# A change to a kernel

A Trainium2 kernel in raw Bass. Each change is traced through the code before it is run; then its result is given, and at the end why.

## The inputs

From the reference program:

~~~python
D_MODEL = 1024
BATCH = 1
SEQ = 512
DEPTH = 4
DEC_BATCH = 8
DEC_SEQ = 8
PAST_LEN = 1024
PAGE_SIZE = 128
N_MIXERS = 3
N_GMLP_LAYERS = (DEPTH + 2) // 3
N_CONV_LAYERS = (DEPTH + 1) // 3
N_MLA_LAYERS = DEPTH // 3
ALPHA = (2.0 * DEPTH) ** 0.25
BETA = (8.0 * DEPTH) ** -0.25
LN_EPS = 1e-5
RMS_EPS = 1e-6
GMLP_DIM = 2 * D_MODEL
GMLP_GROUPS = 8
GMLP_CHUNK = 128
CONV_WIDTH = 31
MLA_HEADS = 8
MLA_Q_RANK = 384
MLA_KV_RANK = 256
MLA_NOPE = 128
MLA_ROPE = 64
MLA_V = 128
ROPE_THETA = 10000.0
Q_BLOCK = 128
MLA_SCALE = (MLA_NOPE + MLA_ROPE) ** -0.5
FFN_DIM = ((8 * D_MODEL + 3 * 256 - 1) // (3 * 256)) * 256
kernel_name = 'hybrid_gmlp_conformer_mla_adaln_deepnorm_step'
~~~

The reference program's inputs, by name, type and shape:

~~~text
x_prompt: float32 [1, 512, 1024]
x_sample: float32 [8, 8, 1024]
cache_ckv: float32 [1, 80, 128, 256]
cache_krope: float32 [1, 80, 128, 64]
state_conv: float32 [1, 8, 30, 1024]
page_table: int32 [8, 8]
c_prompt: float32 [1, 1024]
c_sample: float32 [8, 1024]
ada_w: float32 [4, 1024, 6144]
ada_b: float32 [4, 6144]
ln_mix_g: float32 [4, 1024]
ln_mix_b: float32 [4, 1024]
ln_ffn_g: float32 [4, 1024]
ln_ffn_b: float32 [4, 1024]
ffn_w_gate: float32 [4, 1024, 2816]
ffn_w_up: float32 [4, 1024, 2816]
ffn_w_down: float32 [4, 2816, 1024]
gmlp_w_in: float32 [2, 1024, 4096]
gmlp_ln_g: float32 [2, 2048]
gmlp_ln_b: float32 [2, 2048]
gmlp_w_s: float32 [2, 8, 128, 128]
gmlp_b_s: float32 [2, 8, 128]
gmlp_w_out: float32 [2, 2048, 1024]
conv_w_pw1: float32 [1, 1024, 2048]
conv_b_pw1: float32 [1, 2048]
conv_w_dw: float32 [1, 31, 1024]
conv_b_dw: float32 [1, 1024]
conv_ln_g: float32 [1, 1024]
conv_ln_b: float32 [1, 1024]
conv_w_pw2: float32 [1, 1024, 1024]
conv_b_pw2: float32 [1, 1024]
mla_w_down: float32 [1, 1024, 704]
mla_g_q: float32 [1, 384]
mla_g_kv: float32 [1, 256]
mla_w_uq: float32 [1, 384, 1536]
mla_w_uk: float32 [1, 256, 8, 128]
mla_w_uv: float32 [1, 256, 8, 128]
mla_w_o: float32 [1, 1024, 1024]
~~~

## The kernel

This version passes the check below. Parts that the changes do not touch are left out, as marked.

~~~python
from contextlib import ExitStack
import numpy as np
import concourse.bass as bass
from concourse import mybir
F32 = mybir.dt.float32
F32R = mybir.dt.float32r
I32 = mybir.dt.int32
ACT = mybir.ActivationFunctionType
ALU = mybir.AluOpType
AX = mybir.AxisListType
P = 128
D = 1024
KT = D // P
SEQ = 512
DEC_B, DEC_T = 8, 8
NS = DEC_B * DEC_T
TOK = SEQ + NS
HALF = TOK // 2
HP = SEQ - HALF
TT = 5
DEPTH = 4
NC = 1 + DEC_B
ADA_M = 6 * KT
FFN = 2816
GDIM = 2048
GROUPS = 8
# ... lines 27 to 39 left out
UNIT = 1024
SLOTS, BANKS = 5, 4
# ... lines 42 to 50 left out
RING_T = 4
# ... lines 52 to 57 left out
    def up(self, k=1):
        self.n += k
        return self.n
# ... lines 61 to 64 left out
def half_cols(h):
    return slice(h * HALF, (h + 1) * HALF)
def trunk(nc, A, O):
    ctx = ExitStack()
    with ctx:
        def sem(name):
            return ctx.enter_context(nc.semaphore(name))
        top = [-(-nc.sbuf_base // 64) * 64]
        def at(name, shape, dt, offset):
            return nc.alloc_sbuf_tensor_at(name, shape, dt, offset=offset)
        def size(shape):
            n = 4
            for s in shape[1:]:
                n *= s
            return -(-n // 64) * 64
        def sb(name, shape, dt=F32):
            t = at(name, shape, dt, top[0])
            top[0] += size(shape)
            return t
        def region(nbytes):
            start = top[0]
            top[0] += nbytes
            return start
        class Place:
            def __init__(self, start, nbytes, tag):
                self.at, self.end, self.tag = start, start + nbytes, tag
            def __call__(self, name, shape, dt=F32):
                t = at(name, shape, dt, self.at)
                self.at += size(shape)
                assert self.at <= self.end, (self.tag, name, self.at - self.end)
                return t
        ident = sb("ident", [P, P])
        ones = sb("ones", [P, P])
        xa = sb("xa", [P, KT, TOK])
        par = sb("par", [P, C_END])
        cs = sb("cs", [P, RING_T, KT, NC])
        cb = sb("cb", [P, RING_T, KT, NC])
        ag = sb("ag", [P, 2 * DEPTH + 1, KT])
        ab = sb("ab", [P, 2 * DEPTH + 1, KT])
# ... lines 104 to 112 stand in the diff
        w_lo = sb("w_lo", [P, SLOTS, UNIT], F32R)
        w_raw = at("w_raw", [P, SLOTS, UNIT], F32, top[0] - size([P, SLOTS, UNIT]))
        HB = 2 * KT * TOK * 4
        h_at = region(HB)
        h_hi = at("h_hi", [P, KT, TOK], F32R, h_at)
        h_lo = at("h_lo", [P, KT, TOK], F32R, h_at + HB // 2)
        a_at = region(HB)
        a_hi = at("a_hi", [P, KT, TOK], F32R, a_at)
        a_lo = at("a_lo", [P, KT, TOK], F32R, a_at + HB // 2)
        LNB = 4 * TOK * 8
        ln_at = region(LNB)
# ... lines 124 to 134 left out
        sq = at("sq", [P, KT, TOK], F32, h_at + HB // 2)
        s_at = top[0]
        SB = nc.sbuf_usable_end - s_at
        HFB = 2 * 4 * HALF * 4
        hf_at = s_at + (SB - HFB) // 64 * 64
        hf = at("hf", [P, 2, 4, HALF], F32, hf_at)
        sp0 = Place(s_at, SB, "setup")
        x_in = sp0("x_in", [P, TT, D])
        stage = sp0("stage", [P, 4, P])
        sp1 = Place(s_at, SB, "gmlp")
        v_sb = sp1("v_sb", [P, TT, GDIM])
        wsT = sp1("wsT", [P, GROUPS, P])
# ... lines 147 to 155 stand in the diff
        ws_raw = ga("ws_raw", [P, GROUPS, P])
        wss_raw = ga("wss_raw", [NS, GROUPS, P])
        tril = ga("tril", [P, P])
        ada_w0 = ga("ada_w0", [P, ADA0, 2048])
        bst = ga("bst", [P, TT, GROUPS, 6])
        sp2 = Place(s_at, SB, "conv")
        full = sp2("full", [P, 2, FULL])
        yc = sp2("yc", [P, KT, TOK])
        stT = sp2("stT", [P, KT, DEC_B * CTX])
        snew = sp2("snew", [P, 2, NS])
        wdT = sp2("wdT", [P, KT, CW])
        st = sp2("st", [NS + CTX, D])
# ... lines 168 to 224 left out
        pb = ctx.enter_context(nc.psum_tensor("pb", [P, 8, 512], F32))
# ... lines 226 to 234 left out
        acc_ready = sem("acc_ready")
        acc_free = sem("acc_free")
        aux_ready = sem("aux_ready")
        aux_free = sem("aux_free")
# ... lines 239 to 248 left out
        a_ready = sem("a_ready")
# ... lines 250 to 255 left out
        yc_ready = sem("yc_ready")
        var_ready = sem("var_ready")
        std_ready = sem("std_ready")
        sg_ready = sem("sg_ready")
        v_ready = sem("v_ready")
        ws_in = sem("ws_in")
# ... lines 262 to 267 stand in the diff
        full_ready = sem("full_ready")
        wd_ready = sem("wd_ready")
        diag_free = sem("diag_free")
        diag_ready = sem("diag_ready")
        st_ready = sem("st_ready")
        d_ready = sem("d_ready")
# ... lines 274 to 294 left out
        def one(t, m, cols=slice(None)):
            return t[:, m, cols]
        def per_row(t, e, m):
            r = t[:, e % RING_T, m, :]
            return r[:, 0:1], r[:, 1:NC].unsqueeze(2).to_broadcast([P, DEC_B, DEC_T])
        def bt(ap):
            return ap.rearrange("p (b t) -> p b t", b=DEC_B)
# ... lines 302 to 322 left out
        plan = Plan()
# ... lines 324 to 327 left out
        def plan_down_norm(w, k0, kt, by_half=False):
# ... lines 329 to 434 left out
        def _(sp):
# ... lines 436 to 445 left out
            for name in ("conv_b_pw1", "conv_b_dw", "conv_ln_g", "conv_ln_b", "conv_b_pw2", "c_prompt", "c_sample"):
                src = A[name].rearrange("l (m c) -> (l m) c", c=P)
# ... lines 448 to 451 left out
            for dst, src in loads:
                sp.dma_start(dst, src).then_inc(const_in, 16)
            U = Tally()
            def load_to(end):
                while U.n < end:
                    u = U.n
                    s = u % SLOTS
                    if u >= SLOTS:
                        sp.wait_ge(acc_ready, plan.freed[u - SLOTS])
                    at_ = 0
                    for src in plan.srcs[u]:
                        words = src.shape[1] * src.shape[2]
                        sp.dma_start(w_raw[:, s, at_:at_ + words].rearrange("p (k n) -> p k n", k=src.shape[1]), src
                                     ).then_inc(raw_full[s], 16)
                        at_ += words
                    U.up()
# ... lines 468 to 478 left out
            def ffn(l):
                if l + 1 < DEPTH:
# ... lines 481 to 484 left out
                    for n, (first, count) in enumerate(GU):
# ... lines 486 to 488 left out
                        if n < 2:
                            load_to(plan.mark[l, "d", n])
                            ada_to(l + 1, ada_used_by(n + 1, first + count - 1) + ADA_LEAD)
                load_to(plan.mark[l, "end"])
            ada_to(0, KT)
            a_n = Tally()
            for l in range(DEPTH):
                j, t = l // 3, 2 * l
                if l % 3 == 0:
                    for gg in range(GROUPS):
                        load_to(plan.mark[l, "v", gg])
                        if l == 0:
                            ada_to(0, KT + sum(ADA_V[:gg]) + ADA0)
# ... lines 502 to 508 stand in the diff
                                             .partition_broadcast(P)).then_inc(gb_full[g % 2], 16)
                            sp.dma_start(bsb[:, g % 2, :], A["gmlp_b_s"][j, g:g + 1, :]
                                         .broadcast_to([P, P])).then_inc(gb_full[g % 2], 16)
                            a_n.up(4)
                elif l % 3 == 1:
                    a_n.up(16)
                else:
                    load_to(plan.mark[l, "q"])
# ... lines 517 to 535 left out
                    sp.wait_ge(nm_ready, 4 * HEADS + DEC_B // 2)
# ... lines 537 to 549 left out
            for n in range(2):
                sp.wait_ge(vo_done[n], VOUTS * 16 + 16)
            sp.wait_ge(kv_out, 64)
        @block.gpsimd
        def _(pool):
            DG = Tally()
            def split_to(end):
                while U.n < end:
# ... lines 558 to 562 left out
                    nc.gpsimd.tensor_tensor(w_lo[:, s, 0:w], w_raw[:, s, 0:w], w_hi[:, s, 0:w].bitcast(F32),
                                            ALU.subtract).then_inc(split_full, 1)
                    U.up()
            U = Tally()
# ... lines 567 to 607 left out
        def _(pe):
            pe.sem_inc(diag_free, 2)
            U, G, X, AR, PR, AT, AB = [Tally() for _ in range(7)]
            def take_units(k):
                pe.wait_ge(split_full, U.n + k)
                slots = [(U.n + n) % SLOTS for n in range(k)]
                U.up(k)
                return slots
            def mm(out, lhsT, rhs, start, stop):
                return nc.tensor.matmul(out, lhsT, rhs, start=start, stop=stop)
# ... lines 618 to 639 left out
            def acc_bank():
                pe.wait_ge(acc_free, G.n + 1)
                return G.n % BANKS
            def aux_bank():
                pe.wait_ge(aux_free, X.n + 1)
                return BANKS + X.n % BANKS
            def product(out, ks, w_at, m_hi, m_lo, w_moves=False):
                n = len(ks)
                for q, k in enumerate(ks):
                    s, cols = w_at(k)
# ... lines 650 to 655 left out
            def half_product(slot, kt, h, act, waits=None, a_waits=None):
                b = acc_bank()
                hi, lo = act
                if waits is not None or a_waits is not None:
                    for k in range(kt):
                        if k % 4 == 0 and a_waits is None:
                            pe.wait_ge(h_ready, 4 * waits + 2 * h + k // 4 + 1)
                        elif k % 4 == 0:
                            pe.wait_ge(a_ready, 8 + a_waits + 8 * h + k + 4)
                        for e, (w, a) in enumerate(((w_hi, hi), (w_hi, lo), (w_lo, hi))):
                            last = mm(pb[:, b, 0:HALF], w[:, slot, k * P:(k + 1) * P], a[:, k, half_cols(h)],
                                      k == 0 and e == 0, k == kt - 1 and e == 2)
                else:
                    last = product(pb[:, b, 0:HALF], range(kt), lambda k: (slot, slice(k * P, (k + 1) * P)),
                                   lambda k: hi[:, k, half_cols(h)], lambda k: lo[:, k, half_cols(h)])
                last.then_inc(acc_ready, 1)
                G.up()
            def transposes(parts):
                b = aux_bank()
                for n, (c0, src) in enumerate(parts):
                    rows, cols = src.shape
# ... lines 677 to 686 stand in the diff
            def two_banks(t, h):
                banks = []
                for _ in range(2):
                    banks.append(aux_bank())
                    X.up()
                stat_banks[t, h] = banks
                return [pb[:, b, 0:HALF] for b in banks]
            def second_stats():
                mean_p, sq_p = two_banks(NT.n, 1)
                cols = half_cols(1)
# ... lines 697 to 700 left out
                mm(mean_p, ones[:], part[:, 0, 1, cols], False, True).then_inc(mean_ready, 1)
                mm(sq_p, ones[:], part[:, 1, 1, cols], False, True).then_inc(aux_ready, 1)
# ... lines 703 to 706 left out
            def first_four(t, h, step, units=None):
                for part_ in range(2):
                    pe.wait_ge(h_ready, 4 * t + 2 * h + part_ + 1)
                    for i in range(4):
                        if part_ == 0:
                            if units is not None and i % 2 == 0:
                                units(i // 2)
                            pe.wait_ge(acc_free, G.n + i + 1)
                        for k in range(4 * part_, 4 * part_ + 4):
                            last = step(i, k, (G.n + i) % BANKS)
                        if part_:
                            last.then_inc(acc_ready, 1)
# ... lines 719 to 741 left out
            def conv_stats(h):
                mean_p, sq_p = two_banks("conv", h)
                cols = half_cols(h)
# ... lines 745 to 751 left out
            def down_norm(kt, turn=False, by_half=False):
                slots = []
                for m in range(4):
                    slots += take_units(1)
                    if by_half:
                        half_product(slots[m], kt, 0, (a_hi, a_lo), a_waits=AR.n - 16)
                        continue
                    for h in range(2):
                        pe.wait_ge(a_ready, 8 + AR.n - 1 + h)
                        half_product(slots[m], kt, h, (a_hi, a_lo))
                    if turn and m == 1:
                        ada_turn()
                if by_half:
                    for s in slots:
                        half_product(s, kt, 1, (a_hi, a_lo), a_waits=AR.n - 16)
                slots = []
                for m in range(4):
                    slots += take_units(1)
                    half_product(slots[m], kt, 0, (a_hi, a_lo))
                mean_p, sq_p = two_banks(NT.n, 0)
                cols = half_cols(0)
                pe.wait_ge(part_ready, PT.n + 1)
                mm(mean_p, ones[:], part[:, 0, 0, cols], True, False)
                mm(sq_p, ones[:], part[:, 1, 0, cols], True, False)
                b = acc_bank()
                for k in range(kt):
                    for e, (w, a) in enumerate(((w_hi, a_hi), (w_hi, a_lo), (w_lo, a_hi))):
                        last = mm(pb[:, b, 0:HALF], w[:, slots[0], k * P:(k + 1) * P], a[:, k, half_cols(1)],
                                  k == 0 and e == 0, k == kt - 1 and e == 2)
                    if k == kt // 2 - 1:
                        pe.wait_ge(part_ready, PT.n + 3)
                        mm(mean_p, ones[:], part[:, 0, 1, cols], False, False)
                        pe.wait_ge(y_ready, YR.n + 4)
                        mm(mean_p, ones[:], xa[:, 7, cols], False, True).then_inc(mean_ready, 1)
                        mm(sq_p, ones[:], part[:, 1, 1, cols], False, False)
                        pe.wait_ge(sq_ready, SQ.n + 4)
                        mm(sq_p, ones[:], sq[:, 7, cols], False, True).then_inc(aux_ready, 1)
                last.then_inc(acc_ready, 1)
                G.up()
                for m in range(1, 4):
                    half_product(slots[m], kt, 1, (a_hi, a_lo))
            def gate_up(first, count, wait_h, fresh, more):
# ... lines 794 to 798 left out
                for m in range(2 * fresh, count):
                    s_a, s_b = take_units(2)
                    for h in range(2):
                        for s in (s_a, s_b):
                            half_product(s, KT, h, (h_hi, h_lo))
# ... lines 804 to 806 left out
            for n, rows in enumerate((P, DEPTH * ADA_M - P, P, C_END - C_PW1)):
                transposes([(0, stage[0:rows, n, :])])
            for tt in range(TT):
                rows = P if tt < 4 else NS
                for q in range(2):
                    transposes([(i * P, x_in[0:rows, tt, (4 * q + i) * P:(4 * q + i + 1) * P]) for i in range(4)])
# ... lines 813 to 818 stand in the diff
                for h in range(2):
                    first_tokens(t, h, slots, (256, 256))
                for n, (gg, tt) in enumerate(first_order(GROUPS)):
                    if n < 8:
                        if l == 0 and (gg, tt) == (0, TT - 1):
                            ada_pairs(ADA_V[0])
                        continue
                    if gg not in slots:
                        slots[gg] = take_units(2)
                    b = acc_bank()
                    product(pb[:, b, 0:256], range(KT),
                            lambda k: (slots[gg][k // 4], slice(k % 4 * 256, k % 4 * 256 + 256)),
                            lambda k: h_hi[:, k, token_tile(tt)], lambda k: h_lo[:, k, token_tile(tt)],
                            w_moves=True).then_inc(acc_ready, 1)
# ... lines 833 to 866 stand in the diff
                t = 2 * l
                def state_turns():
                    pe.wait_ge(st_in_full, 48)
                    transposes([(k * CW, wd_in[:, k * P:(k + 1) * P]) for k in range(KT)])
                    for k in range(KT):
                        transposes([(n * 4 * CTX, st_in[:, n, k * P:(k + 1) * P]) for n in range(2)])
# ... lines 873 to 876 left out
                for m in range(KT):
# ... lines 878 to 888 left out
                    last.then_inc(aux_ready, 1)
# ... lines 890 to 897 left out
            def tok_major(chunk, tt, kts, hi, lo):
                slots, slot_of, n = chunk
                b = acc_bank()
                product(pb[:, b, 0:n], range(kts),
                        lambda k: (slots[slot_of(k)[0]], slice(slot_of(k)[1] * n, (slot_of(k)[1] + 1) * n)),
                        lambda k: hi[:, k, token_tile(tt)], lambda k: lo[:, k, token_tile(tt)],
                        w_moves=True).then_inc(acc_ready, 1)
                G.up()
            def mla(l):
# ... lines 907 to 921 left out
                for k in range(6):
                    def src(tt):
# ... lines 924 to 1081 left out
            for tt in range(TT):
                pe.wait_ge(xa_ready, 16 * 2 * DEPTH + (8 if tt < 2 else 16))
                cols = slice(tt * P, min((tt + 1) * P, TOK))
# ... lines 1085 to 1092 left out
        def _(act):
            fn = nc.scalar.activation
            G, Q, SV, VNA, KA = Tally(), Tally(), Tally(), Tally(), Tally()
# ... lines 1096 to 1103 left out
            def down_norm():
                square(0, 4, 0)
                square(0, 4, 1)
                square(4, 7, 0)
                square(7, 8, 0)
                G.up(16)
# ... lines 1110 to 1115 left out
            def apply(t, early, loads=None):
                for h in range(2):
# ... lines 1118 to 1122 left out
                    for g in range(2):
# ... lines 1124 to 1126 left out
                        for i in range(4):
# ... lines 1128 to 1130 left out
                            for dst in (hf[:, g, i, 0:w], h_hi[:, m, h * HALF:h * HALF + w]):
                                last = fn(dst, xa[:, m, h * HALF:h * HALF + w], ACT.Identity,
                                          scale=cs[:, t % RING_T, m, 0:1], bias=cb[:, t % RING_T, m, 0:1])
# ... lines 1134 to 1140 left out
            def residuals(t):
                act.wait_ge(h_ready, 4 * (t + 1))
                for h in range(2):
                    for m in range(KT):
                        fn(xa[:, m, half_cols(h)], xa[:, m, half_cols(h)], ACT.Identity,
                           scale=ag[:, t, m:m + 1], bias=ab[:, t, m:m + 1]).then_inc(xa_ready, 1)
            def final():
                t = 2 * DEPTH
                for h in range(2):
                    deviation(t, h)
                    for m in range(KT):
                        if m % 2 == 0:
                            act.wait_ge(n_ready, 8 * t + 4 * h + m // 2 + 1)
                        fn(xa[:, m, half_cols(h)], xa[:, m, half_cols(h)], ACT.Identity,
                           scale=ag[:, t, m:m + 1], bias=ab[:, t, m:m + 1]).then_inc(xa_ready, 1)
                    if h == 0:
                        square(4, 8, 1)
            def gate(q, b, func, **kw):
                act.wait_ge(acc_free, G.n - 2 + BANKS)
                act.wait_ge(acc_ready, G.n + 1)
                fn(sg[:, q, :], pb[:, b, 0:HALF], func, **kw).then_inc(sg_ready, 1)
# ... lines 1162 to 1173 left out
            def conv_gate(m, q):
                act.wait_ge(acc_free, G.n - 2 + BANKS)
                act.wait_ge(acc_ready, G.n + 2)
                fn(sg[:, q, :], pb[:, (G.n + 1) % BANKS, 0:HALF], ACT.Sigmoid, bias=one1(par, m, C_PW1 + KT)
                   ).then_inc(sg_ready, 1)
                G.up(2)
            def gmlp_v(gg, tt):
                act.wait_ge(acc_ready, G.n + 1)
                fn(v_sb[:, tt, gg * 256:(gg + 1) * 256], pb[:, G.n % BANKS, 0:256], ACT.Gelu).then_inc(v_ready, 1)
# ... lines 1183 to 1186 left out
            def gmlp(l):
                j, ws = l // 3, A["gmlp_w_s"][l // 3]
                act.wait_ge(ws_zero, j + 1)
                act.dma_start(ws_raw[:], ws.rearrange("g t s -> t g s")).then_inc(ws_in, 16)
                act.dma_start(tril[:], A["c_tril"]).then_inc(ws_in, 16)
                for b in range(DEC_B):
                    act.dma_start(wss_raw[8 * b:8 * b + 8, :, NS + 8 * b:NS + 8 * b + 8],
                                  ws[:, 0:8, 0:8].rearrange("g t s -> t g s")).then_inc(ws_in, 16)
                for n, (gg, tt) in enumerate(first_order(GROUPS)):
                    if n == 10:
                        residuals(2 * l)
                    if n >= 4:
# ... lines 1199 to 1220 stand in the diff
                for n in range(2):
                    act.dma_start(st_in[:, n, :], st[n * 4 * CTX:(n + 1) * 4 * CTX]).then_inc(st_in_full, 16)
                act.dma_start(wd_in[:], A["conv_w_dw"][0]).then_inc(st_in_full, 16)
                act.dma_start(O["new_conv_sample"][0, :, 0:CTX - DEC_T, :],
                              A["state_conv"][0, :, DEC_T:, :]).then_inc(out_done, 16)
            def conv_first():
                for m in range(2):
                    conv_gate(m, m)
            def conv(l):
                conv_first()
                residuals(2 * l)
                for m in range(KT):
# ... lines 1233 to 1235 left out
                    fn(sqy[:, m % 2, :], yc[:, m, :], ACT.Square).then_inc(ysq_ready, 1)
# ... lines 1237 to 1240 left out
                act.dma_start(O["new_conv_prompt"][0, 0], st_p).then_inc(out_done, 16)
                act.dma_start(O["new_conv_sample"][0, :, CTX - DEC_T:, :], st_s).then_inc(out_done, 16)
                for h in range(2):
                    deviation("conv", h)
                for h in range(2):
                    for g in range(2):
                        n = 2 * h + g
                        act.wait_ge(yn_ready, n + 1)
                        if n >= 2:
                            act.wait_ge(a_ready, KA.n + 8 + 4 * (n - 1))
                        for i in range(4):
                            m = 4 * g + i
                            last = fn(hf[:, g, i, :], yc[:, m, half_cols(h)], ACT.Silu,
                                      scale=par[:, C_CG + m:C_CG + m + 1], bias=par[:, C_CB + m:C_CB + m + 1])
# ... lines 1255 to 1265 left out
            def mla(l):
# ... lines 1267 to 1306 left out
                for p in range(DEC_B // 2):
                    act.wait_ge(nm_ready, NA + p + 1)
                    for q in range(3):
                        k0, k1 = (q * 512, (q + 1) * 512) if q < 2 else (PAST, PAST + P)
                        fn(sp_[:, k0:k1], pb[:, score_banks[p][q], 0:k1 - k0], ACT.Exp, scale=SCALE,
                           bias=satt[:, 0:1], accum_out=satt[:, 1 + q:2 + q])
# ... lines 1313 to 1334 left out
        def _(dve):
            v = nc.vector
            G, X, XR, SG = Tally(), Tally(), Tally(), Tally()
            ST, SQ, GB = Tally(), Tally(), [Tally(), Tally()]
            def aux():
                dve.wait_ge(aux_ready, XR.up())
                b = BANKS + X.n % BANKS
                X.up()
                return b
            def split(hi, lo, src):
                v.tensor_copy(hi, src)
                dve.drain()
                return v.tensor_tensor(lo, src, hi.bitcast(F32), ALU.subtract)
# ... lines 1348 to 1371 left out
            AG, AC, PR = Tally(), Tally(), Tally()
# ... lines 1373 to 1377 left out
            def ada_coefs(l, g):
                def add(dst, e):
# ... lines 1380 to 1384 left out
                def scaled(t):
                    n = t % 2
                    tr = t % RING_T
                    if t:
                        gain, bias = [ln_rows(2 * (1 - n) + e, l - 1 + n).unsqueeze(2).to_broadcast([P, KT, NC])
# ... lines 1390 to 1422 left out
            SQ, HF = Tally(), Tally()
            def add_norm(e, m, h):
                gp, gs = per_row(gate, e, m)
                dve.wait_ge(acc_ready, G.n + 1)
                ps = pb[:, G.n % BANKS, 0:HALF]
                w = HP if h else HALF
                y = one(xa, m, slice(h * HALF, h * HALF + w))
                if h:
                    v.tensor_tensor(bt(ps[:, HP:HALF]), bt(ps[:, HP:HALF]), gs, ALU.mult)
                last_ = v.scalar_tensor_tensor(out=y, in0=ps[:, 0:w], scalar=gp, in1=y, op0=ALU.mult, op1=ALU.add)
                if h:
                    dve.drain()
                    ys = one(xa, m, slice(SEQ, TOK))
                    last_ = v.tensor_tensor(ys, ys, ps[:, HP:HALF], ALU.add)
                last_.then_inc(acc_free, 1)
                G.up()
# ... lines 1439 to 1476 left out
            def halves(h, g):
# ... lines 1478 to 1482 left out
                v.tensor_tensor(h_lo[:, ms, half_cols(h)], hf[:, g], h_hi[:, ms, half_cols(h)].bitcast(F32),
                                ALU.subtract).then_inc(h_ready, 1)
            def down_norm(e, early=None, turn=False, by_half=False):
# ... lines 1486 to 1529 left out
                second.invert()
                for g in range(2):
                    for m0 in (4 * g, 4 * g + 2):
                        second.normalise(m0, m0 + 2)
                    if not last:
                        samples(t, g)
                        if g == 0:
# ... lines 1537 to 1564 stand in the diff
                v.tensor_tensor(pr[:, q, :], pb[:, (G.n + 1) % BANKS, 0:HALF], sg[:, q, :], ALU.mult
                                ).then_inc(acc_free, 2)
                G.up(2)
            def gated_split(m, h, q):
                dve.drain()
                split(one(a_hi, m, half_cols(h)), one(a_lo, m, half_cols(h)), pr[:, q, :]).then_inc(a_ready, 1)
            def gated(m, h, q):
                gated_product(h, q)
                gated_split(m, h, q)
            def ffn_first():
# ... lines 1575 to 1588 left out
            def gmlp_v(gg, tt):
                dve.wait_ge(v_ready, VV.up())
                v.bn_stats(bst[:, tt, gg, :], v_sb[:, tt, gg * 256:(gg + 1) * 256]).then_inc(acc_free, 1)
                G.up()
            def gmlp_first():
                for n in range(4):
                    gmlp_v(n // 2, n % 2)
            def gmlp(l):
                j = l // 3
                v.memset(wss_raw[:], 0.0).then_inc(ws_zero, 1)
                for n, (gg, tt) in enumerate(first_order(GROUPS)):
                    if n >= 4:
# ... lines 1601 to 1670 stand in the diff
                dve.wait_ge(acc_ready, G.n + 2)
                dve.wait_ge(sg_ready, SG.up())
                ps = pb[:, G.n % BANKS, 0:HALF]
                w = HALF if h == 0 else HP
                if h:
                    v.scalar_tensor_tensor(out=snew[:, m % 2, :], in0=ps[:, HP:HALF], scalar=b1,
                                           in1=sg[:, q, HP:HALF], op0=ALU.add, op1=ALU.mult)
                v.scalar_tensor_tensor(out=full[:, m % 2, CTX + h * HALF:CTX + h * HALF + w],
                                       in0=ps[:, 0:w], scalar=b1, in1=sg[:, q, 0:w],
                                       op0=ALU.add, op1=ALU.mult).then_inc(acc_free, 2)
# ... lines 1681 to 1684 left out
            def conv(l):
# ... lines 1686 to 1688 left out
                v.tensor_copy(wdT[:].rearrange("p k w -> p (k w)"), pb[:, aux(), 0:KT * CW]).then_inc(aux_free, 1)
                for m in range(KT):
                    v.tensor_copy(stT[:, m, :], pb[:, aux(), 0:DEC_B * CTX]).then_inc(aux_free, 1)
# ... lines 1692 to 1701 left out
                def taps(m):
                    yp, ys = one(yc, m, slice(0, SEQ)), bt(one(yc, m, slice(SEQ, TOK)))
# ... lines 1704 to 1715 left out
                    v.reduce_sum(ys, prods[m % 2][:], AX.X).then_inc(prod_used, 1)
                    v.scalar_tensor_tensor(out=yp, in0=pb[:, aux(), :], scalar=bd, in1=yp, op0=ALU.add, op1=ALU.add)
                    dve.drain().then_inc(aux_free, 2)
# ... lines 1719 to 1721 left out
                    for dst, n, c0 in ((st_p, CTX, 0), (st_s, NS, P)):
                        last_ = v.tensor_copy(dst[:, m * P:(m + 1) * P], pb[0:n, b, c0:c0 + P])
                    last_.then_inc(aux_free, 1)
# ... lines 1725 to 1757 left out
            def mla(l):
# ... lines 1759 to 1790 left out
                for k in range(6):
                    for n, (cols, src) in enumerate(((slice(0, SEQ), slice(0, SEQ)), (slice(SEQ, TOK), slice(NS, P)))):
                        ps = pb[:, aux(), src]
# ... lines 1794 to 1825 left out
                def evac_absorbed(h):
                    for c in range(2):
                        for hf_ in range(2):
                            dve.wait_ge(acc_ready, G.n + 1)
                            ps = pb[:, G.n % BANKS, 0:HALF]
# ... lines 1831 to 1845 left out
                for q in range(4):
                    v.tensor_copy(qrT[:, q, 0:SEQ], pb[:, aux(), :]).then_inc(aux_free, 1)
                    ps = pb[:, aux(), NS:P]
                    for n in range(2):
                        for hh in range(2):
                            last_ = v.tensor_copy(
# ... lines 1852 to 2006 left out
def kernel(**inputs):
# ... lines 2008 to 2011 left out
    feeds, A, O = {}, {}, {}
    for name, a in arrays.items():
        feeds["in_" + name] = a
        A[name] = nc.dram_tensor("in_" + name, a.shape, mybir.dt.from_np(a.dtype), kind="ExternalInput").ap()
    for name, shape in OUTS_.items():
        O[name] = nc.dram_tensor("out_" + name, shape, F32, kind="ExternalOutput").ap()
# ... lines 2018 to 2020 left out
~~~

## The check

Each version is built for the chip and then run in the instruction-level simulator with its race detector on. The run must end, and the outputs must be finite and agree with the reference within bounds. A version can fail by a data race, a semaphore race, a deadlock, NaN or inf, wrong values, a read of memory that it has not written, or a refusal by the build. The simulator fills memory that was never written with NaN and refuses most reads of bytes that still belong to an earlier tile.

## Change 1, to the kernel above

~~~diff
--- before.py
+++ after.py
@@ -104,9 +104,9 @@
         gate = sb("gate", [P, RING_T, KT, NC])
         cact = sb("cact", [P, KT, CP])
         mtmp = sb("mtmp", [P, KT, NC])
-        ada_row = sb("ada_row", [P, 512])
+        ada_row_at = region(size([P, TOK]))
+        ada_row = at("ada_row", [P, 512], F32, ada_row_at)
         epsl = sb("epsl", [P, 2])
-        smt = sb("smt", [P, NS])
         pt_sb = sb("pt_sb", [1, DEC_B * PAGES], I32)
         w_hi_at = top[0]
         w_hi = sb("w_hi", [P, SLOTS, UNIT], F32R)
@@ -147,9 +147,10 @@
         wssT = sp1("wssT", [P, GROUPS, NS])
         bag = sp1("bag", [P, TT, 2])
         vrs = sp1("vrs", [P, TT])
+        vnb = sp1("vnb", [P, TT])
         gl = Place(ln_at, LNB, "gmlp-ln")
         vn = gl("vn", [P, 2, TT, 256])
-        u_sb = gl("u_sb", [P, TOK])
+        u_sb = (gl("u_sb0", [P, TOK]), at("u_sb1", [P, TOK], F32, ada_row_at))
         gbt = gl("gbt", [P, 2, 2, 256])
         bsb = gl("bsb", [P, 2, P])
         ga = Place(a_at, HB, "gmlp-act")
@@ -262,6 +263,8 @@
         ws_zero = sem("ws_zero")
         ws_ready = sem("ws_ready")
         gb_full = [sem(f"gb_full{i}") for i in range(2)]
+        vr_ready = sem("vr_ready")
+        vh_ready = sem("vh_ready")
         vn_ready = sem("vn_ready")
         vo_done = [sem(f"vo_done{i}") for i in range(2)]
         st_in_full = sem("st_in_full")
@@ -502,7 +505,7 @@
                     sp.wait_ge(h_ready, 4 * t + 4)
                     for ph in range(2):
                         for g in range(4 * ph, 4 * ph + 4):
-                            load_to(plan.mark[l, ph, 2 * (g % 4)])
+                            load_to(plan.mark[l, 0, 8] + 4 if g == 4 else plan.mark[l, ph, 2 * (g % 4)])
                             sp.wait_ge(a_ready, 8 + a_n.n - 4)
                             for n, name in enumerate(("gmlp_ln_g", "gmlp_ln_b")):
                                 sp.dma_start(gbt[:, g % 2, n, :], A[name][j, g * 256:(g + 1) * 256]
@@ -677,10 +680,21 @@
                     last = nc.tensor.transpose(pb[0:cols, b, c0:c0 + rows], src, ident[0:rows, 0:rows])
                 last.then_inc(aux_ready, 1)
                 X.up()
-            def down(kt):
+            def down(kt, late=0):
                 for m in range(KT):
                     (s,) = take_units(1)
                     for h in range(2):
+                        if m == 0 and h == 0 and late:
+                            b = acc_bank()
+                            for k in range(kt):
+                                if k in (0, kt - late):
+                                    pe.wait_ge(a_ready, 8 + AR.n - 2 * (late if k == 0 else 0))
+                                for e, (w, a) in enumerate(((w_hi, a_hi), (w_hi, a_lo), (w_lo, a_hi))):
+                                    last = mm(pb[:, b, 0:HALF], w[:, s, k * P:(k + 1) * P], a[:, k, 0:HALF],
+                                              k == 0 and e == 0, k == kt - 1 and e == 2)
+                            last.then_inc(acc_ready, 1)
+                            G.up()
+                            continue
                         pe.wait_ge(a_ready, 8 + AR.n - 1 + h)
                         half_product(s, kt, h, (a_hi, a_lo))
             PT, YR, SQ, NT = Tally(), Tally(), Tally(), Tally(1)
@@ -813,6 +827,11 @@
             pe.wait_ge(act_c, 1)
             ada_pairs(KT)
             ada_turn()
+            def spatial_turns(l):
+                pe.wait_ge(ws_ready, l // 3 + 1)
+                for q in range(2):
+                    transposes([(i * P, ws_raw[:, 4 * q + i, :]) for i in range(4)])
+                transposes([(g * NS, wss_raw[:, g, :]) for g in range(GROUPS)])
             def gmlp(l):
                 t = 2 * l
                 slots = {}
@@ -833,34 +852,37 @@
                     G.up()
                     if l == 0 and tt == TT - 1:
                         ada_pairs(ADA_V[gg])
-                pe.wait_ge(ws_ready, l // 3 + 1)
-                for q in range(2):
-                    transposes([(i * P, ws_raw[:, 4 * q + i, :]) for i in range(4)])
-                transposes([(g * NS, wss_raw[:, g, :]) for g in range(GROUPS)])
+                    if (gg, tt) == (3, TT - 1):
+                        spatial_turns(l)
                 if l == 0:
                     ada_turn()
+                def gated_u(i):
+                    (s,) = take_units(1)
+                    for h in range(2):
+                        half_product(s, KT, h, (h_hi, h_lo))
+                def spatial(i):
+                    g, mt = divmod(i, 2)
+                    pe.wait_ge(vn_ready, VN.n + g + 1)
+                    b = aux_bank()
+                    for tt in range(4):
+                        last = mm(pb[:, b, tt * P:(tt + 1) * P], vn[:, g % 2, tt, mt * P:(mt + 1) * P],
+                                  one(wsT, g), True, True)
+                    last.then_inc(aux_ready, 1)
+                    X.up()
+                    b = aux_bank()
+                    mm(pb[:, b, 0:NS], vn[:, g % 2, 4, mt * P:(mt + 1) * P], one(wssT, g),
+                       True, True).then_inc(aux_ready, 1)
+                    X.up()
                 for ph in range(2):
-                    for g in range(4 * ph, 4 * ph + 4):
-                        gg = g % 2
-                        VN.up()
-                        for mt in range(2):
-                            (s,) = take_units(1)
-                            for h in range(2):
-                                half_product(s, KT, h, (h_hi, h_lo))
-                            pe.wait_ge(vn_ready, VN.n)
-                            b = aux_bank()
-                            for tt in range(4):
-                                last = mm(pb[:, b, tt * P:(tt + 1) * P], vn[:, gg, tt, mt * P:(mt + 1) * P],
-                                          one(wsT, g), True, True)
-                            last.then_inc(aux_ready, 1)
-                            X.up()
-                            b = aux_bank()
-                            mm(pb[:, b, 0:NS], vn[:, gg, 4, mt * P:(mt + 1) * P], one(wssT, g),
-                               True, True).then_inc(aux_ready, 1)
-                            X.up()
+                    gated_u(8 * ph)
+                    for i in range(8 * ph, 8 * ph + 8):
+                        if i % 8 < 7:
+                            gated_u(i + 1)
+                        spatial(i)
                     AR.up(16)
                     if ph == 0:
-                        down(KT)
+                        down(KT, late=2)
+                VN.up(GROUPS)
                 down_norm(KT)
             VN = Tally()
             def conv(l):
@@ -1199,22 +1221,39 @@
                         gmlp_v(gg, tt)
                 act.wait_ge(var_ready, SV.up())
                 fn(vrs[:], bag[:, :, 1], ACT.Sqrt, bias=epsl[:, 0:1]).then_inc(std_ready, 1)
-                for ph in range(2):
-                    for g in range(4 * ph, 4 * ph + 4):
-                        gg = g % 2
-                        act.wait_ge(vn_ready, VNA.up())
-                        act.dma_start(O["new_gmlp_v_sample"][l // 3].rearrange("b t c -> (b t) c")
-                                      [:, g * 256:(g + 1) * 256], vn[NS:P, gg, 4, :]).then_inc(vo_done[gg], 16)
-                        for mt in range(2):
-                            for h in range(2):
-                                act.wait_ge(acc_ready, G.n + 1)
-                                act.wait_ge(a_ready, KA.n + 7)
-                                fn(u_sb[:, half_cols(h)], pb[:, G.n % BANKS, 0:HALF], ACT.Gelu
-                                   ).then_inc(sg_ready, 1)
-                                G.up()
-                                KA.up()
-                    if ph == 0:
+                def normalise_v(g):
+                    if g == 0:
+                        act.wait_ge(vr_ready, j + 1)
+                    act.wait_ge(vo_done[g % 2], 16 + 16 * (VNA.n + g) // 2 - 8 * (g % 2))
+                    if g >= 2:
+                        act.wait_ge(a_ready, 8 + KA.n + 4 * (g - 1))
+                    for tt in range(TT):
+                        last = fn(vn[:, g % 2, tt, :], v_sb[:, tt, g * 256:(g + 1) * 256], ACT.Identity,
+                                  scale=vrs[:, tt:tt + 1], bias=vnb[:, tt:tt + 1])
+                    last.then_inc(vh_ready, 1)
+                normalise_v(0)
+                for g in range(GROUPS):
+                    for i in (2 * g, 2 * g + 1):
+                        for h in range(2):
+                            act.wait_ge(acc_ready, G.n + 1)
+                            if h == 0:
+                                act.wait_ge(acc_free, BANKS + G.n)
+                            if i >= 2 and h == 0:
+                                act.wait_ge(a_ready, 8 + KA.n + 2 * (i - 1))
+                            fn(u_sb[i % 2][:, half_cols(h)], pb[:, G.n % BANKS, 0:HALF], ACT.Gelu
+                               ).then_inc(sg_ready, 1)
+                            G.up()
+                        act.drain().then_inc(acc_free, 2)
+                        if i % 2 == 0:
+                            act.wait_ge(vn_ready, VNA.n + g + 1)
+                            act.dma_start(O["new_gmlp_v_sample"][j].rearrange("b t c -> (b t) c")
+                                          [:, g * 256:(g + 1) * 256], vn[NS:P, g % 2, 4, :]).then_inc(vo_done[g % 2], 16)
+                    if g + 1 < GROUPS:
+                        normalise_v(g + 1)
+                    if g == 3:
                         G.up(16)
+                VNA.up(GROUPS)
+                KA.up(32)
                 down_norm()
             def conv_loads():
                 st = A["state_conv"][0].rearrange("b r d -> (b r) d")
@@ -1537,28 +1576,11 @@
                             early()
                         halves(1, g)
                 SQ.up(7)
-            def add_product(e, m, h):
-                gp, gs = per_row(gate, e, m)
-                if h:
-                    dve.drain()
-                dve.wait_ge(acc_ready, G.n + 1)
-                ps = pb[:, G.n % BANKS, 0:HALF]
-                w = HP if h else HALF
-                y = one(xa, m, slice(h * HALF, h * HALF + w))
-                if h:
-                    v.tensor_tensor(bt(smt[:]), bt(ps[:, HP:HALF]), gs, ALU.mult)
-                last_ = v.scalar_tensor_tensor(out=y, in0=ps[:, 0:w], scalar=gp, in1=y, op0=ALU.mult, op1=ALU.add)
-                if h:
-                    dve.drain()
-                    ys = one(xa, m, slice(SEQ, TOK))
-                    last_ = v.tensor_tensor(ys, ys, smt[:], ALU.add)
-                last_.then_inc(acc_free, 1)
-                G.up()
             def down(e):
                 dve.wait_ge(xa_ready, 16 * (e + 1))
                 for m in range(KT):
                     for h in range(2):
-                        add_product(e, m, h)
+                        add_norm(e, m, h)
             def gated_product(h, q):
                 dve.wait_ge(acc_ready, G.n + 2)
                 dve.wait_ge(sg_ready, SG.up())
@@ -1601,70 +1623,73 @@
                         gmlp_v(gg, tt)
                     if l == 0 and tt == TT - 1:
                         ada_pairs(0, ADA_V[gg])
+                    if (gg, tt) == (2, TT - 1):
+                        dve.wait_ge(ws_in, 160 * (j + 1))
+                        v.tensor_tensor(ws_raw[:], ws_raw[:], tril[:].unsqueeze(1).to_broadcast([P, GROUPS, P]),
+                                        ALU.mult)
+                        v.tensor_tensor(wss_raw[:, :, NS:], wss_raw[:, :, NS:],
+                                        tril[0:NS, 0:NS].unsqueeze(1).to_broadcast([NS, GROUPS, NS]), ALU.mult)
+                        dve.drain().then_inc(ws_ready, 1)
+                    if (gg, tt) == (4, 0):
+                        for q in range(2):
+                            v.tensor_copy(wsT[:, 4 * q:4 * q + 4, :].rearrange("p g t -> p (g t)"), pb[:, aux(), :]
+                                          ).then_inc(aux_free, 1)
+                        v.tensor_copy(wssT[:].rearrange("p g t -> p (g t)"), pb[:, aux(), :]).then_inc(aux_free, 1)
                 dve.drain()
                 for tt in range(TT):
                     v.bn_aggr(bag[:, tt, :], bst[:, tt].rearrange("p g s -> p (g s)"))
                 dve.drain().then_inc(var_ready, 1)
-                dve.wait_ge(ws_in, 160 * (j + 1))
-                v.tensor_tensor(ws_raw[:], ws_raw[:], tril[:].unsqueeze(1).to_broadcast([P, GROUPS, P]), ALU.mult)
-                v.tensor_tensor(wss_raw[:, :, NS:], wss_raw[:, :, NS:],
-                                tril[0:NS, 0:NS].unsqueeze(1).to_broadcast([NS, GROUPS, NS]), ALU.mult)
-                dve.drain().then_inc(ws_ready, 1)
                 dve.wait_ge(std_ready, ST.up())
                 v.reciprocal(vrs[:], vrs[:])
                 dve.drain()
-                for q in range(2):
-                    v.tensor_copy(wsT[:, 4 * q:4 * q + 4, :].rearrange("p g t -> p (g t)"), pb[:, aux(), :]
-                                  ).then_inc(aux_free, 1)
-                v.tensor_copy(wssT[:].rearrange("p g t -> p (g t)"), pb[:, aux(), :]).then_inc(aux_free, 1)
+                v.scalar_tensor_tensor(out=vnb[:], in0=bag[:, :, 0], scalar=-1.0, in1=vrs[:], op0=ALU.mult, op1=ALU.mult)
+                dve.drain().then_inc(vr_ready, 1)
                 if l == 0:
                     ada_coefs(0, 2)
-                for ph in range(2):
-                    for i in range(2):
-                        for gg in range(2):
-                            g = i * 2 + (4 * ph + gg)
-                            dve.wait_ge(gb_full[gg], GB[gg].up(48))
-                            dve.wait_ge(vo_done[gg], VO.n + 16)
-                            for tt in range(TT):
-                                v.tensor_scalar(vn[:, gg, tt, :], v_sb[:, tt, g * 256:(g + 1) * 256],
-                                                bag[:, tt, 0:1], vrs[:, tt:tt + 1], ALU.subtract, ALU.mult)
-                            for n, op in enumerate((ALU.mult, ALU.add)):
-                                dve.drain()
-                                last_ = v.tensor_tensor(vn[:, gg], vn[:, gg],
-                                                        gbt[:, gg, n, :].unsqueeze(1).to_broadcast([P, TT, 256]), op)
-                            last_.then_inc(vn_ready, 1)
-                            for mt in range(2):
-                                m = i * 4 + (2 * gg + mt)
-                                bp, bs_ = aux(), aux()
-                                dve.wait_ge(aux_ready, XR.n)
-                                pp = pb[:, bp, :].rearrange("p (c t) -> p c t", c=4)
-                                v.tensor_tensor(pp, pp, bsb[:, gg, :].unsqueeze(1).to_broadcast([P, 4, P]), ALU.add)
-                                ps = bt(pb[:, bs_, 0:NS])
-                                v.tensor_tensor(ps, ps, bsb[:, gg, 0:DEC_T].unsqueeze(1)
-                                                .to_broadcast([P, DEC_B, DEC_T]), ALU.add)
-                                dve.drain()
-                                for h in range(2):
-                                    dve.wait_ge(sg_ready, SG.up())
-                                    if h == 0:
-                                        v.tensor_tensor(u_sb[:, 0:HALF], u_sb[:, 0:HALF], pb[:, bp, 0:HALF], ALU.mult)
-                                    else:
-                                        v.tensor_tensor(u_sb[:, HALF:SEQ], u_sb[:, HALF:SEQ], pb[:, bp, HALF:SEQ],
-                                                        ALU.mult).then_inc(aux_free, 1)
-                                        v.tensor_tensor(u_sb[:, SEQ:], u_sb[:, SEQ:], pb[:, bs_, 0:NS], ALU.mult
-                                                        ).then_inc(aux_free, 1)
-                                    dve.drain().then_inc(acc_free, 1)
-                                    split(one(a_hi, m, half_cols(h)), one(a_lo, m, half_cols(h)), u_sb[:, half_cols(h)]
-                                          ).then_inc(a_ready, 1)
-                                    G.up()
-                            if gg:
-                                VO.up(16)
-                    if ph:
-                        for n in range(2):
-                            dve.wait_ge(vo_done[n], VO.n + 16)
-                    if ph:
-                        down_norm(2 * l, ffn_first)
-                    else:
+                def gains(g):
+                    gg = g % 2
+                    dve.wait_ge(gb_full[gg], GB[gg].up(48))
+                    dve.wait_ge(vh_ready, VO.n + g + 1)
+                    for n, op in enumerate((ALU.mult, ALU.add)):
+                        last_ = v.tensor_tensor(vn[:, gg], vn[:, gg],
+                                                gbt[:, gg, n, :].unsqueeze(1).to_broadcast([P, TT, 256]), op)
+                        dve.drain()
+                    dve.sem_inc(vn_ready, 1)
+                def gated_tile(i):
+                    g = i // 2
+                    m, q, bias = i % 8, i % 2, bsb[:, g % 2, :]
+                    bp, bs_ = aux(), aux()
+                    dve.wait_ge(aux_ready, XR.n)
+                    pp, ps = pb[:, bp, :], pb[:, bs_, 0:NS]
+                    v.tensor_tensor(pp.rearrange("p (c t) -> p c t", c=4), pp.rearrange("p (c t) -> p c t", c=4),
+                                    bias.unsqueeze(1).to_broadcast([P, 4, P]), ALU.add)
+                    v.tensor_tensor(bt(ps), bt(ps), bias[:, 0:DEC_T].unsqueeze(1).to_broadcast([P, DEC_B, DEC_T]),
+                                    ALU.add)
+                    dve.drain()
+                    dve.wait_ge(sg_ready, SG.up(2))
+                    parts = ((slice(0, SEQ), pp), (slice(SEQ, TOK), ps))
+                    for cols, src in parts:
+                        v.tensor_tensor(src, u_sb[q][:, cols], src, ALU.mult)
+                    dve.drain()
+                    for cols, src in parts:
+                        v.tensor_copy(a_hi[:, m, cols], src)
+                    dve.drain()
+                    for cols, src in parts:
+                        last_ = v.tensor_tensor(a_lo[:, m, cols], src, a_hi[:, m, cols].bitcast(F32), ALU.subtract)
+                    dve.drain().then_inc(a_ready, 2)
+                    dve.sem_inc(aux_free, 2)
+                    G.up(2)
+                gains(0)
+                for i in range(16):
+                    gated_tile(i)
+                    if i % 2 == 0 and i < 14:
+                        gains(i // 2 + 1)
+                    if i == 7:
                         down(2 * l)
+                VO.up(GROUPS)
+                for n in range(2):
+                    dve.wait_ge(vo_done[n], 16 + 8 * VO.n)
+                down_norm(2 * l, ffn_first)
             VV, VO = Tally(), Tally()
             def gated_in(m, h, q):
                 b1 = one1(par, m, C_PW1)
~~~

### Trace

1. Hunks in order:
- `ada_row` becomes `ada_row_at = region(size([P, TOK]))`; `smt` goes.
- `vnb` is added; `u_sb` becomes a pair, `u_sb1` lying on `ada_row`.
- New semaphores `vr_ready` and `vh_ready`.
- SP: `load_to` changes at g == 4.
- PE: `down(kt, late)`; `spatial_turns` moves to after (3, 4); `gated_u(i+1)` is issued ahead of `spatial(i)`.
- ACT: normalises v, double-buffers u and increments `acc_free`.
- DVE: `add_product` goes, `add_norm` is used; `gains` and `gated_tile` replace the old loop.

2. Space. The old `ada_row` plus `smt` is 2048 + 256 = 2304 bytes; the new region is 576 * 4 = 2304. The "gmlp-ln" place holds 10240 + 2304 + 4096 + 1024 = 17664 of 18432. `vnb` adds 64 bytes to the setup/gmlp area. Nothing tight is visible.

3. Can `u_sb[1]` overwrite a live `ada_row`? ACT first writes it at i = 1, after `acc_ready` of `gated_u(1)`. PE issues that after `ada_turn()`, and matmuls complete in program order, so the read has finished. Later `ada_pairs` calls on DVE follow tile 15. Closed.

4. Moved spatial turns. DVE masks at (2, 4), after `ws_in` >= 160*(j+1): 16 + 16 + 8*16 = 160. PE transposes after (3, 4) and after `ada_pairs(ADA_V[3])`. DVE copies three aux banks at (4, 0), after its own `ada_pairs` for 3. Aux order agrees on both sides. Three transposes fit four banks, and the copies wait for nothing that PE issues after product (4, 0). No cycle.

5. `vn` and the gains. `normalise_v(g)` waits `a_ready` >= 8 + 4(g-1), so tiles through 2g-3 are complete and both PE and DVE have finished with that half. Its `vo_done` value is 16 + 8g - 8(g%2): 16, 16, 32, 32, matching one 16 per output on top of the initial 16. DVE ends on 16 + 64 = 80 after four outputs per half. For g = 0, `vr_ready` follows the drain behind `vnb`. Algebra: v*r + (-mean*r) is right.

6. Cycle check for `gains(g+1)`, called after tile 2g. It needs `normalise_v(g+1)`, which needs Gelu of unit 2g+1. PE issued `gated_u(2g+1)` before `spatial(2g)`, and u_sb[1] waits 8 + 4g, tile 2g-1. All are already past.

7. SP. g = 2 waits `a_ready` 12 (tiles 0 and 1), g = 4 waits 20 (tiles 0 to 5), so gbt and bsb halves are free. `gains(4)` now precedes tile 7, hence the new bound. If `mark[l, 0, 8]` counts eight u units, then the +4 reaches down unit 3, whose slot was held by u unit 6 and is freed before `spatial(5)`. The Plan lines are left out, so the existence and value of that mark are not shown.

8. `down(KT, late=2)`: AR.n = 16. k = 0 waits 20 (tiles 0 to 5), k = 6 waits 24. Steps of 2 in `a_ready` also satisfy 23 and 24 together. Tile 8 overwrites `a_hi[:, 0]` only after DVE's `down` has waited for all 16 groups. Fine.

9. `gated_tile`: each tensor_tensor has one PSUM input, fp32 PSUM outputs stay within a bank, and drains separate dependent operations. `dve.sem_inc(aux_free, 2)` is a sequencer increment, but a drain stands in front of it; the Trainium skill's PSUM page warns about an increment on a trailing nop and names drain as waiting for an idle engine. `SG.up(2)` covers both halves of u.

10. `acc_free` now has two incrementing engines. At the v-to-u boundary, ACT waits `acc_free` >= BANKS + G.n at h == 0, so all DVE increments have arrived. At the unit 8 boundary the same line covers the 16 increments of `down`, given `G.up(16)`.

11. The opposite direction, ACT to DVE at unit 7: could DVE's first `down` increment come before ACT's `act.drain().then_inc(acc_free, 2)` for unit 7? `gains(4)` at i = 6 waits for `vh_ready` from `normalise_v(4)`, which ACT issues after unit 7's drain. That orders it.

12. The same direction at unit 15. ACT's order is Gelu h0 (sg_ready), Gelu h1 (sg_ready), drain, `acc_free` += 2. Of ACT's signals, DVE's tile 15 waits only for `sg_ready`. The last `gains` is `gains(7)` at i = 12, ordered after unit 13. The wait on `vo_done[1]` covers the DMA issued at i = 14, before unit 15's Gelus. No printed DVE wait covers unit 15's increment.

13. Numbers, counting groups from the first u unit: units 0 to 7 are groups 0 to 15, down 16 to 31, units 8 to 15 are 32 to 47. Before unit 15's release, `acc_free` = 4 + 46 = 50. PE's `down_norm` takes group 48 (needs 49) and 49 (needs 50). Group 50 needs 51. `a_ready` from tile 15 lets these start and says nothing of ACT's drain. DVE's `add_norm` on group 48 ends with `last_.then_inc(acc_free, 1)`, giving 51. Alternatively ACT's +2 gives 52. So PE's wait for 51 can be met by either increment, with no order between them.

14. Is there a data hazard as well? Group 50 reuses group 46's bank, whose reader is unit 15's first Gelu. That Gelu's `sg_ready` was awaited by DVE before its increment, so the bytes are safe. What remains is a semaphore race. The opening lines of DVE's `down_norm` are left out; the printed `add_norm` waits only for `acc_ready`. ACT's own `down_norm` squares follow the drain, but they need y first and cannot order the first add.

15. Remaining values: `add_norm` scales the sample columns in PSUM and drains before its add, so dropping `smt` is sound. Old waits on `a_ready` in ACT are replaced by the i >= 2 wait.

16. Weighing. Data, slots and counts hold as far as the printed lines show. The one unclosed place is unit 15's `acc_free` increment against DVE's first release in `down_norm`, met at l = 0. The forecast is a semaphore race; the doubt lies in unseen `down_norm` lines and in whether the order happens to be covered there.

Verdict before the run: it fails with a semaphore race (chance of passing: 42 in 100).

### Result

The version failed with a semaphore race.

~~~text
SemaphoreRace: PE (I-6890) waits for semaphore $120 acc_free >= 91, which can be met by Activation (I-28279) (incremented it to 92) and also by DVE (I-30654) (incremented it to 93): on hardware the wait may pass after either.
~~~

## Why change 1 failed

Another version passed the same check. Against the failing version:

~~~diff
--- before.py
+++ after.py
@@ -1684,6 +1684,8 @@
                     gated_tile(i)
                     if i % 2 == 0 and i < 14:
                         gains(i // 2 + 1)
+                    if i % 8 == 7:
+                        dve.wait_ge(acc_free, BANKS + G.n)
                     if i == 7:
                         down(2 * l)
                 VO.up(GROUPS)
~~~

The deciding rule is the message's: a wait is refused if unordered increments can each meet it. In the failing version ACT frees the u groups with `act.drain().then_inc(acc_free, 2)`, while DVE frees the groups of `down_norm` with `last_.then_inc(acc_free, 1)` in `add_norm`. The blamed site is likely the end of layer 0's gMLP. There are 4 initial counts, 40 v groups, 16 u, 16 down and 16 u groups. Before the release of tile 15 the semaphore stands at 4 + 86 = 90. PE's third `down_norm` group, number 90, waits for 91. ACT raises 90 to 92, and DVE's first release then makes 93. Of ACT's signals for unit 15, DVE had waited only for `sg_ready`, which precedes ACT's drain, so DVE could also supply 91.

The repair's `dve.wait_ge(acc_free, BANKS + G.n)` is 4 + 88 = 92 after tile 15, so ACT's increment comes first. This cures the order. At i == 7, `gains(4)` already gave it.

By the code a chip run would not be harmed here: DVE waited for both Gelus of tile 15 through `SG.up(2)` before any release, so the banks of groups 86 and 87 were already read, and group 92 needs 93, which takes at least one DVE release. Not run on a chip.

The trace in hindsight. The forecast was right, and for the real cause. Steps 12 and 13 decided it: no DVE wait covers the last ACT release, and PE's third `down_norm` group can be met by either engine. Step 13 counts from the first u unit; adding the 40 v groups turns its 50, 51 and 52 into 90, 91 and 92, as in the message. Step 14 rested on the left-out opening of DVE's `down_norm`; the result settles that nothing there orders the releases. Step 7 rested on left-out Plan lines, and the repaired version, which keeps that bound, passed the check. Step 11's order at tile 7 holds by the code, which makes the repair's wait there redundant.

To carry over. When the release of a shared counting semaphore moves from one engine to another for some groups, check every hand-over in both directions: where a wait can be met by either engine's increment, the next engine's first increment needs a wait that covers the previous engine's last increment, or must be ordered after every wait that counts that increment, and a wait for its data alone does not give that.
